# A change to a kernel

A Trainium2 kernel in raw Bass. Each change is traced through the code before it is run; then its result is given, and at the end why.

## The inputs

From the reference program:

~~~python
D_MODEL = 1024
BATCH = 1
SEQ = 256
DEPTH = 2
N_META = 16
D_CONV = 512
CONV_A_WIDTH = 3
DN_HEADS = 4
DN_HEAD_DIM = 128
DN_DIM = DN_HEADS * DN_HEAD_DIM
DN_CONV_WIDTH = 4
DN_CHUNK = 64
D_MIX = D_CONV + DN_DIM
IN_DIM = 3 * D_CONV + 4 * DN_DIM + 2 * DN_HEADS
SWA_HEADS = 16
SWA_KV_HEADS = 4
SWA_HEAD_DIM = 64
SWA_WINDOW = 128
SWA_BLOCK = 128
D_FF = 2816
FFN_CONV_WIDTH = 3
EPS = 1e-6
N_EVEN = (DEPTH + 1) // 2
N_ODD = DEPTH // 2
N_HEADS = 16
HEAD_DIM = D_MODEL // N_HEADS
D_FF_2 = 4 * D_MODEL
N_MIXERS = 2
N_A_LAYERS = (DEPTH + 1) // 2
N_B_LAYERS = DEPTH // 2
NUM_BUCKETS = 32
MAX_DISTANCE = 128
MOBA_BLOCK = 256
MOBA_TOPK = 3
MOBA_Q_CHUNK = 64
DSA_Q_LORA = 256
DSA_KV_LORA = 256
IDX_HEADS = 8
IDX_DIM = 64
DSA_TOPK_MAX = 256
DSA_Q_CHUNK = 128
DSA_IN_DIM = DSA_Q_LORA + DSA_KV_LORA + IDX_DIM + IDX_HEADS
NEG = -1e30
_drawn_inputs = setup_inputs
def setup_inputs(seed=0):
    out = dict(first_inputs(seed))
    for name, value in second_inputs(seed + 1).items():
        if name != "x":
            out[name + "_2"] = value
    return out
def setup_inputs(seed=0):
    import zlib
    import numpy as np
    out = dict(_drawn_inputs(seed))
    spreads = {}
    factors = {'swa_q_norm_w': 5.555,
     'swa_k_norm_w': 5.458,
     'swa_sinks': 8.0,
     'dsa_g_q_2': 3.002,
     'dsa_g_kv_2': 4.969}
    for name, (base, spread) in spreads.items():
        noise = np.random.default_rng([zlib.crc32(name.encode()), seed]).standard_normal(out[name].shape)
        drawn = base * np.exp(spread * noise) if base else spread * noise
        out[name] = __import__('jax').numpy.asarray(drawn.astype(out[name].dtype))
    for name, factor in factors.items():
        out[name] = (out[name] * factor).astype(out[name].dtype)
    return out
~~~

## The kernel

This version passes the check below. Parts that the changes do not touch are left out, as marked.

~~~python
from contextlib import ExitStack
import numpy as np
import concourse.bass as bass
from concourse import mybir
F32 = mybir.dt.float32
F32R = mybir.dt.float32r
ALU = mybir.AluOpType
ACT = mybir.ActivationFunctionType
AX_X = mybir.AxisListType.X
P = 128
D = 1024
KD = D // P
META = 16
SEQ = 256
T = META + SEQ
DFF = 2816
DFF2 = 4096
GATES = DFF // P
EPS = 1e-6
# ... lines 20 to 22 left out
HEADS = 16
HD = 64
# ... lines 25 to 38 left out
RING = 4
# ... lines 40 to 51 left out
    at, out = 0, {}
# ... lines 53 to 59 left out
    def __init__(self, name, tiles, chunks, per_tile, per_piece, piece0, tile0):
        self.name, self.tiles, self.chunks = name, tiles, chunks
        self.per_tile, self.per_piece = per_tile, per_piece
        self.piece0, self.tile0 = piece0, tile0
        self.pieces = tiles * per_tile // per_piece
        self.width = chunks * per_piece // per_tile * P
def plan():
    out, piece, tile = {}, 0, 0
    for name, tiles, chunks, per_tile, per_piece in LINEARS:
# ... lines 69 to 75 left out
def build(nc, x_t, weights, params_d, consts_d, rel_scratch, out_t):
    ctx = ExitStack()
    with ctx:
        sems = {}
        def S(name):
            if name not in sems:
                sems[name] = ctx.enter_context(nc.semaphore(name))
            return sems[name]
# ... lines 84 to 86 left out
        top, where = [0], {}
        def place(at, name, shape, dt=F32):
            n = 1
            for s in shape[1:]:
                n *= s
            assert at + n <= words, (name, at + n, words)
            return nc.alloc_sbuf_tensor_at(name, shape, dt, offset=base + 4 * at), at + (n + 7) // 8 * 8
# ... lines 94 to 104 left out
        y_hi = sb("y_hi", [P, KD, T], F32R)
        y_lo = sb("y_lo", [P, KD, T], F32R)
# ... lines 107 to 114 left out
        cb = sb("cb", [P, 2, T])
        sg = sb("sg", [P, 2, T])
        vr = sb("vr", [P, 2, T])
        av = sb("av", [P, 2, T])
        small = sb("small", [P, 64])
        relv = sb("relv", [HEADS, VLEN])
        u_at = top[0]
        u_end = words
        a_hi, at = place(u_at, "a_hi", [P, GATES, T], F32R)
        a_lo, _ = place(at, "a_lo", [P, GATES, T], F32R)
        m_hi, at = place(u_at, "m_hi", [P, DFF2 // P, SEQ], F32R)
        m_lo, _ = place(at, "m_lo", [P, DFF2 // P, SEQ], F32R)
        def U(specs, at):
            out = []
            for name, shape in specs:
                t, at = place(at, name, shape)
                out.append(t)
            assert at <= u_end, (specs[-1][0], at, u_end)
            return out
        def sb_alias(name, shape, over):
            return place(where[over.name], name, shape)[0]
# ... lines 136 to 138 left out
        def prm_col(name, j=0, n=P):
            a = PARAM_AT[name][0] + j
            return prm[0:n, a:a + 1] if isinstance(a, int) else prm[0:n, bass.ds(a, 1)]
        bank = [ctx.enter_context(nc.psum_tensor(f"bank{i}", [P, 512], F32)) for i in range(8)]
        ident = C("ident")
# ... lines 144 to 148 left out
        evac_done = S("evac_done")
        x_hi_ready, x_lo_ready = S("x_hi_ready"), S("x_lo_ready")
        y_hi_ready, y_lo_ready = S("y_hi_ready"), S("y_lo_ready")
# ... lines 152 to 155 left out
        part_loaded = [S(f"part_loaded{i}") for i in range(KD // 2)]
# ... lines 157 to 161 left out
        Y0 = {"mix_out": 0, "swa_out": 8, "moba_out": 16, "dsa_q": 24, "dsa_out": 28}
# ... lines 163 to 196 left out
        def act_round(act, g, i=0, step=RING):
            if g >= END_PIECE:
                return
            slot, turn = at_piece(g, i, step)
            act.wait_ge(landed[slot], 16 * (g // RING + 1) + i * (16 * step // RING))
            if g >= RING:
                act.wait_ge(piece_used, g - RING + 1 + i * step)
            nc.scalar.activation(w_hi[:, slot, 0:WIDTHS[g]], raw[:, slot, 0:WIDTHS[g]],
                                 ACT.Copy).then_inc(hi_ready, 1)
        def dve_rest(dve, g, i=0, step=RING):
            if g >= END_PIECE:
                return
            slot, _ = at_piece(g, i, step)
            dve.wait_ge(hi_ready, g + 1 + i * step)
            nc.vector.tensor_tensor(w_lo[:, slot, 0:WIDTHS[g]], raw[:, slot, 0:WIDTHS[g]],
                                    w_hi[:, slot, 0:WIDTHS[g]].bitcast(F32),
                                    ALU.subtract).then_inc(lo_ready, 1)
# ... lines 214 to 226 left out
        def pe_tile(pe, lin, t, i=0, step=0, ready=None, part=None):
# ... lines 228 to 259 left out
        def pe_linear(pe, name, tiles=None):
# ... lines 261 to 403 left out
            def low(j, i):
                dve.wait_ge(a_hi_ready, a0 + j + 1 + 2 * i)
                nc.vector.tensor_tensor(a_lo[:, j + 2 * i, c0:], av[:, j % 2, c0:],
                                        a_hi[:, j + 2 * i, c0:].bitcast(F32),
                                        ALU.subtract).then_inc(a_lo_ready, 1)
# ... lines 409 to 475 left out
        sqb, _ = place(squares_at, "sqb", [P, 8, T])
        kd, _ = place(squares_at + 2 * 3 * 512, "kd", [P, 3, 512])
        oT = place(where[y_hi.name] + 4 * T, "oT", [P, 4, T])[0]
        pb, _ = place(u_at + 12 * T + 3 * 4 * T, "pb", [P, 2, 512])
        state, _ = place(squares_at + 3 * 3 * 512, "state", [P, 2, 4, P])
        xm, _ = place(u_at + 8 * T, "xm", [P, 2, 512])
        xt, _ = place(u_at + 12 * T + 2 * 4 * T, "xt", [P, 2, 512])
        rr, at = place(where[y_lo.name] + 4 * T, "rr", [P, 512])
        vn, _ = place(at, "vn", [P, 512])
        gates_at = squares_at + 5 * 3 * 512 + 2 * T
        xm0, _ = place(gates_at, "xm0", [META, 4 * META])
        pb0, _ = place(gates_at + T, "pb0", [META, 4 * META])
        xt0, _ = place(gates_at + 2 * T, "xt0", [META, 4 * META])
# ... lines 489 to 541 left out
            def slot(t, i):
                def read_out():
                    wait_tile(dve, lin, t, i, 4)
                    nc.vector.tensor_tensor(gb[:, t % 2, IN_UP:], tile_bank(lin, t)[:, 0:T], rstd[:],
                                            ALU.mult).then_inc(evac_done, 1)
                dve_rest(dve, lin.piece0 + t + AHEAD, i, 4)
                if t == 0:
                    dve_rstd(dve, name)
                    read_out()
                else:
                    conv(t - 1, i, nothing, read_out, nothing)
# ... lines 553 to 719 left out
        def act_mix(act, name):
# ... lines 721 to 725 left out
            def slot(t, i):
                act_round(act, lin.piece0 + t + AHEAD, i, 4)
                if t == 0:
                    act_std(act, name)
                else:
                    tap3(t - 1, i)
                if t > 1:
                    silu(t - 2, i)
# ... lines 734 to 771 left out
            nc.scalar.activation(l2s[:], bank[5][0:8, 0:T], ACT.Sqrt, bias=eps[0:8, 0:1],
                                 scale=1.0).then_inc(S("l2_std"), 1)
# ... lines 774 to 792 left out
            for i, (x, n) in enumerate(ROWS):
# ... lines 794 to 798 left out
                for hd in range(4):
                    hs = slice(hd * P, (hd + 1) * P)
                    ins = nc.scalar.activation(
                        (bv if x == 8 else kd)[0:c, n, hs], bank[4 - 4 * (i % 2)][0:c, hs], ACT.Copy,
                        scale=colsb[0:c, n, 32 + hd:33 + hd] if x == 8 else kdc[0:c, n, hd:hd + 1])
# ... lines 804 to 826 left out
            nc.scalar.activation(l2s[0:4, :], bank[5][0:4, 0:T], ACT.Sqrt, bias=eps[0:4, 0:1],
                                 scale=1.0 / P).then_inc(S("on_std"), 1)
# ... lines 829 to 879 left out
        def pe_mix(pe, name):
# ... lines 881 to 895 left out
            for n, (t0, c) in enumerate(CH):
                tr = nc.tensor.transpose(bank[6][0:c, n * 36:(n + 1) * 36], ba[0:36, t0:t0 + c],
                                         ident[0:36, 0:36])
            tr.then_inc(S("cols_ps"), 1)
# ... lines 900 to 923 left out
            for i, (x, n) in enumerate(ROWS):
# ... lines 925 to 927 left out
                for hd in range(4):
                    tr = nc.tensor.transpose(bank[4 - 4 * (i % 2)][0:c, hd * P:(hd + 1) * P],
                                             qkv[:, x + hd, t0:t0 + c], ident)
                tr.then_inc(S("rows_done"), 1)
# ... lines 932 to 1016 left out
            side(15)
            pe.wait_ge(S("on_ready"), 1)
            for hd in range(4):
# ... lines 1020 to 1026 stand in the diff
                self.q, self.k, self.v = q, k, v
                self.bias_a, self.bias_b, self.scale = bias_a, bias_b, scale
                self.sm, self.pt, self.st = tiles
                signals = (("scores", 2), ("max", 4), ("negmax", 2), ("exp", 4), ("rec", 2), ("p", 4),
                           ("turned", 2), ("pt", 2), ("o", 1))
                self.s = {k: S(f"pair_{k}") for k, _ in signals}
                self.before = {k: paired.get(k, 0) for k, _ in signals}
                for k, per_pair in signals:
                    paired[k] = self.before[k] + per_pair * HEADS // 2
# ... lines 1036 to 1042 stand in the diff
        SCORE_BANKS = (bank[2], bank[3])
# ... lines 1044 to 1057 stand in the diff
                u = 2 * p + j
                at.wait(pe, "p", 2 * u + 2)
                if p:
                    at.wait(pe, "pt", 2 * p - 1 + j)
                for dst, c in ((0, at.c0 + at.first), (P, at.first), (2 * P, at.first + P)):
                    tr = nc.tensor.transpose(TURN_BANKS[j][:, dst:dst + P], at.slot(u)[:, c:c + P], ident)
# ... lines 1064 to 1094 stand in the diff
                sink = prm_col("sinks", u) if at.extra else GONE
                nc.vector.tensor_scalar(at.st[:, u, 2:4], at.st[:, u, 0:2], sink, -1.0, ALU.max,
                                        ALU.mult).then_inc(at.s["negmax"], 1)
        def pair_norm(dve, at, p):
            for j in range(2):
                u = 2 * p + j
                at.wait(dve, "exp", 2 * u + 2)
                nc.vector.reciprocal(at.st[:, u, 6:8], at.st[:, u, 4:6]).then_inc(at.s["rec"], 1)
                at.wait(dve, "rec", u + 1)
                if at.first:
                    nc.vector.tensor_tensor(
                        smx[:, p % 2, :, HD * j:HD * j + META],
                        at.slot(u)[:, 0:2 * at.c0].rearrange("p (x c) -> p x c", x=2)[:, :, 0:META],
                        at.st[:, u, 6:8].unsqueeze(2).to_broadcast([P, 2, META]), ALU.mult)
                for x, c0, w in at.parts():
                    c0, w = c0 + at.first, w - at.first
                    nc.vector.tensor_scalar(at.slot(u)[:, c0:c0 + w], at.slot(u)[:, c0:c0 + w],
                                            at.st[:, u, 6 + x:7 + x], None,
# ... lines 1113 to 1119 stand in the diff
                u = 2 * p + j
                at.wait(act, "negmax", u + 1)
                for x, c0, w in at.parts():
                    nc.scalar.activation(at.slot(u)[:, c0:c0 + w + at.extra], at.slot(u)[:, c0:c0 + w + at.extra],
                                         ACT.Exp, bias=at.st[:, u, 2 + x:3 + x],
                                         accum_out=at.st[:, u, 4 + x:5 + x]).then_inc(at.s["exp"], 1)
        def pair_copies(act, at, p):
            for j in range(2):
                at.wait(act, "turned", 2 * p + j + 1)
                nc.scalar.activation(at.pt[:, p % 2, j, :], TURN_BANKS[j][:, 0:3 * P],
# ... lines 1130 to 1136 stand in the diff
        (qs, sqr, vrow, sm_s, pt_s, ptx, st_s, ks4, kr4, smm, ptm, mst, vmbd, kbd, msv, rqv, msm, rqm,
         halves, sel4, smx) = U([
            ("qs", [P, 12, T]), ("sqr", [P, 3, T]), ("vrow", [P, 2, 256]), ("sm_s", [P, 4, SM_W]),
            ("pt_s", [P, 2, 2, 3 * P]), ("ptx", [P, 2, 2 * P]), ("st_s", [P, HEADS, 8]), ("ks4", [4, T]),
# ... lines 1141 to 1152 left out
        SWA_EARLY = 6
        SWA0 = LIN["swa_in"].tile0
        META_IN = bank[(SWA0 + 10) % 2]
        META_OUT = bank[(SWA0 + 11) % 2]
        def swa_square(t):
            return sqr[:, (t + 2) % 3, :]
        def dve_swa(dve, name):
            lin = LIN[name]
            def tile(t):
                wait_tile(dve, lin, t)
                nc.vector.tensor_tensor(qs[:, SWA_AT[t], :], tile_bank(lin, t)[:, 0:T], rstd[:],
                                        ALU.mult).then_inc(evac_done, 1)
# ... lines 1165 to 1176 left out
            nc.vector.reciprocal(kr4[:], ks4[:]).then_inc(S("swa_dve"), 1)
# ... lines 1178 to 1214 left out
            for p in range(SWA_STEPS):
# ... lines 1216 to 1229 left out
                if p == 7:
# ... lines 1231 to 1233 left out
                    nc.vector.tensor_tensor(
                        y_lo[:, :, 0:META], META_OUT[:, P:2 * P].rearrange("p (t q) -> p t q", q=META),
                        y_hi[:, :, 0:META].bitcast(F32), ALU.subtract).then_inc(S("meta_dve"), 1)
        def act_swa(act, name):
            lin = LIN[name]
            def squares_mean(t):
                act.wait_ge(S("rq_sum"), t + 1)
                nc.scalar.activation(msm[:, 2 * t:2 * t + 2], bank[7][0:META, 64 + 2 * t:66 + 2 * t], ACT.Copy,
                                     bias=EPS, scale=1.0 / HD).then_inc(S("ms_ready"), 1)
                nc.scalar.activation(msv[:, 4 * t:4 * t + 4], bank[7][:, 4 * t:4 * t + 4], ACT.Copy, bias=EPS,
                                     scale=1.0 / HD).then_inc(S("ms_ready"), 1)
# ... lines 1245 to 1249 left out
            nc.scalar.activation(ks4[:], bank[5][0:4, 0:T], ACT.Sqrt, bias=eps[0:4, 0:1],
                                 scale=1.0 / HD).then_inc(S("swa_act"), 1)
# ... lines 1252 to 1254 left out
            nc.scalar.activation(vrow[:].rearrange("p c v -> p (c v)"), bank[6][:],
                                 ACT.Copy).then_inc(S("swa_act"), 1)
# ... lines 1257 to 1320 left out
        def pe_swa(pe, name):
# ... lines 1322 to 1335 left out
            def extra_turn(p):
# ... lines 1337 to 1339 left out
                for dst, x in ((0, 1), (P, 0)):
                    tr = nc.tensor.transpose(bank[7][:, 2 * P + dst:2 * P + dst + P], smx[:, p % 2, x, :], ident)
# ... lines 1342 to 1359 left out
            for c in range(2):
                for f in range(2):
                    tr = nc.tensor.transpose(bank[6][:, 256 * c + P * f:256 * c + P * (f + 1)],
# ... lines 1363 to 1377 left out
            for p in range(SWA_STEPS):
# ... lines 1379 to 1400 left out
                if p == 7:
                    pe.wait_ge(S("meta_dve"), 3)
                    for t in range(HEADS // 2):
                        tr = nc.tensor.transpose(META_OUT[:, META * t:META * (t + 1)],
# ... lines 1405 to 1418 left out
        MOBA_EARLY = 7
# ... lines 1420 to 1430 left out
        def dve_moba(dve, name):
            lin = LIN[name]
            def tile(t):
                wait_tile(dve, lin, t)
                dst, n = qm[:, 8 * (t % 3) + t // 3, :], SEQ
# ... lines 1436 to 1465 left out
        def act_moba(act, name):
# ... lines 1467 to 1473 left out
            for p in range(HEADS // 2):
# ... lines 1475 to 1479 left out
                nc.scalar.activation(vrow_m[:, :, p * P:(p + 1) * P],
                                     bank[7][:, 0:SEQ].rearrange("p (c k) -> p c k", c=2),
                                     ACT.Copy).then_inc(S("mv_ready"), 1)
# ... lines 1483 to 1490 left out
        def pe_moba(pe, name):
            lin = LIN[name]
            out = LIN["moba_out"]
            def value_turn(p):
                pe.wait_ge(evac_done, lin.tile0 + 3 * p + 3)
                if p:
                    pe.wait_ge(S("mv_ready"), p)
                for c in range(2):
                    tr = nc.tensor.transpose(bank[7][:, c * P:(c + 1) * P],
                                             qm[:, 16 + p, c * P:(c + 1) * P], ident)
                tr.then_inc(S("mv_turned"), 1)
            def early(c):
                pe.wait_ge(y_lo_ready, Y0["moba_out"] + c + 1)
            pe_linear(pe, name, 3)
            for p in range(HEADS // 2):
                t = 3 * p + 3
                pe.wait_ge(evac_done, lin.tile0 + 3 * p + 2)
# ... lines 1508 to 1516 left out
                else:
                    pe_tile(pe, out, 0, ready=early, part=(0, MOBA_EARLY))
                    moba.wait(pe, "max", 2 * HEADS)
# ... lines 1520 to 1531 left out
        def dve_mlp(dve, name):
            lin = LIN[name]
            def low(t, i):
                dve.wait_ge(a_hi_ready, ACT0[name] + t + 1 + 4 * i)
                nc.vector.tensor_tensor(m_lo[:, t + 4 * i, :], av[:, t % 2, 0:SEQ],
                                        m_hi[:, t + 4 * i, :].bitcast(F32),
                                        ALU.subtract).then_inc(a_lo_ready, 1)
            def slot(t, i):
                dve_rest(dve, lin.piece0 + t + AHEAD, i, 4)
                if t == 0:
                    dve_rstd(dve, name)
                wait_tile(dve, lin, t, i, 4)
                nc.vector.scalar_tensor_tensor(out=vr[:, t % 2, 0:SEQ], in0=tile_bank(lin, t)[:, 0:SEQ],
                                               scalar=0.0, in1=rstd[:, 0:SEQ], op0=ALU.max,
                                               op1=ALU.mult).then_inc(evac_done, 1)
                if t:
                    low(t - 1, i)
            mlp_rounds(dve, lin, slot)
            low(lin.tiles - 1, 0)
        def act_mlp(act, name):
            lin = LIN[name]
            def slot(t, i):
                act_round(act, lin.piece0 + t + AHEAD, i, 4)
                if t == 0:
                    act_std(act, name)
                else:
                    squares(t - 1, i)
            def squares(t, i):
                act.wait_ge(evac_done, lin.tile0 + t + 1 + 4 * i)
                nc.scalar.activation(av[:, t % 2, 0:SEQ], vr[:, t % 2, 0:SEQ],
                                     ACT.Square).then_inc(S("mlp_sq"), 1)
                nc.scalar.activation(m_hi[:, t + 4 * i, :], vr[:, t % 2, 0:SEQ],
# ... lines 1564 to 1579 stand in the diff
        DSA_EARLY = 5
        dsa = Pairs(
            "dsa", "dsa_out", 2 * P, P, 0, 0,
# ... lines 1583 to 1590 stand in the diff
                dve.wait_ge(S("c_std_ready"), g + 1)
                nc.vector.reciprocal(c_rec[:, 2 * g:2 * g + 2],
                                     c_std[:, 2 * g:2 * g + 2]).then_inc(S("c_rec_ready"), 1)
# ... lines 1594 to 1608 stand in the diff
                    dve_rstd(dve, name)
                wait_tile(dve, lin, t)
                nc.vector.tensor_tensor(ds_[:, t, :], tile_bank(lin, t)[:, 0:SEQ], rstd[:, 0:SEQ],
                                        ALU.mult).then_inc(evac_done, 1)
                if t == 3:
                    reciprocals(0)
# ... lines 1615 to 1629 stand in the diff
                dve.wait_ge(S("relu_done"), hd + 1)
                for x, (c0, w, w0) in enumerate(groups):
                    prev = (C("causal")[:, 2 * P - w:2 * P] if hd == 0 else score[:, c0:c0 + w])
                    if hd:
                        dve.wait_ge(S("score_done"), 2 * hd - 1 + x)
                    nc.vector.scalar_tensor_tensor(
                        out=score[:, c0:c0 + w], in0=rl[:, hd % 4, c0:c0 + w],
                        scalar=head_w[:, w0 + hd:w0 + hd + 1], in1=prev, op0=ALU.mult,
# ... lines 1638 to 1645 stand in the diff
                    else:
                        dve.wait_ge(S("taken"), 2 * r - 1 + x)
                    nc.vector.max(top8[:, 8 * x:8 * x + 8], score[:, c0:c0 + w]).then_inc(S("top8"), 1)
                for x, (c0, w, _) in enumerate(groups):
                    dve.wait_ge(S("top8"), 2 * r + 1 + x)
                    nc.vector.match_replace(score[:, c0:c0 + w], top8[:, 8 * x:8 * x + 8],
                                            score[:, c0:c0 + w], GONE).then_inc(S("taken"), 1)
# ... lines 1653 to 1684 stand in the diff
                    act.wait_ge(S("c_ready"), f + 1)
                    nc.scalar.activation(y_hi[:, f, META:T], ds_[:, f, :], ACT.Copy).then_inc(y_hi_ready, 1)
            def keep(lin, t, dst, scale=1.0):
                wait_tile(act, lin, t)
                nc.scalar.activation(dst, tile_bank(lin, t)[:, 0:SEQ], ACT.Copy,
                                     scale=scale).then_inc(evac_done, 1)
            def queries(*tiles):
                for t in tiles:
                    keep(q, t, qq[:, t - 4, :], HD ** -0.5)
            def relus(*heads):
                for hd in heads:
                    act.wait_ge(S("idx_done"), hd + 1)
                    if hd >= 4:
                        act.wait_ge(S("score_done"), 2 * hd - 6)
                    nc.scalar.activation(rl[:, hd % 4, :], bank[4 + hd % 4][:, 0:3 * P],
                                         ACT.Relu).then_inc(S("relu_done"), 1)
            for t in range(6):
                act_round(act, lin.piece0 + t + AHEAD)
                if t == 0:
                    act_std(act, name)
                if t == 3:
                    deviations(0)
                if t == 4:
                    high(0)
            deviations(1)
# ... lines 1710 to 1726 stand in the diff
                if t % 4 == 3:
                    act_round(act, v.piece0 + 2 + t // 4)
            act_round(act, v.piece0 + 4)
            act.wait_ge(piece_used, v.piece0 + 2)
            for b in range(4):
                ins = nc.scalar.activation(vrow_d[:, b // 2, 512 * (b % 2):512 * (b % 2 + 1)], bank[4 + b][:],
                                           ACT.Copy)
                if b % 2:
                    ins.then_inc(evac_done, 1)
            for p in range(HEADS // 2 + 2):
# ... lines 1737 to 1740 left out
                if p > 1:
                    pair_high(act, dsa, p - 2)
        def pool_dsa(pool, name):
            lin = LIN[name]
            for f in range(4):
# ... lines 1746 to 1778 stand in the diff
                    for c0, w, g in ((0, 2 * P, 1), (2 * P, P, 0)):
                        for j in range(2):
                            if hd >= 4 and g:
                                pe.wait_ge(S("relu_done"), hd + j - 3)
                            r = slice(HD * j, HD * j + HD)
                            mm = nc.tensor.matmul(bank[4 + (hd + j) % 4][:, c0:c0 + w],
                                                  qq[r, 8 + hd // 2, P * g:P * (g + 1)], ds_[r, 4, 0:w],
                                                  start=True, stop=True)
                            if g == 0:
                                mm.then_inc(S("idx_done"), 1)
            pe_linear(pe, name, 3)
            sums(0)
            pe_tile(pe, lin, 3)
# ... lines 1792 to 1794 left out
            pe_tile(pe, lin, 5)
            for c in range(2):
                pe.wait_ge(y_lo_ready, Y0["dsa_q"] + c + 1)
# ... lines 1798 to 1822 stand in the diff
                pe.wait_ge(lo_ready, g + 1)
                for b in range(4):
                    tok, cs = META + P * (b // 2), slice(512 * (b % 2), 512 * (b % 2 + 1))
                    xh, xl = y_hi[:, 2 + c, tok:tok + P], y_lo[:, 2 + c, tok:tok + P]
                    nc.tensor.matmul(bank[4 + b][:], xh, w_hi[:, slot, cs], start=(c == 0), stop=False)
                    nc.tensor.matmul(bank[4 + b][:], xl, w_hi[:, slot, cs], start=False, stop=False)
                    mm = nc.tensor.matmul(bank[4 + b][:], xh, w_lo[:, slot, cs], start=False, stop=(c == 1))
                mm.then_inc(piece_used, 1)
# ... lines 1831 to 1861 stand in the diff
            for c in range(KD):
                nc.vector.scalar_tensor_tensor(out=fin[:, c, :], in0=h[:, c, META:T],
                                               scalar=prm_col("final", c), in1=rstd[:, 0:SEQ],
# ... lines 1865 to 1886 left out
        def _(sp):
            def load(lin, g, i=0):
                slot, turn = at_piece(g, i, RING)
                if g >= RING:
                    sp.wait_ge(lo_ready, g - RING + 1 + i * RING)
                sp.dma_start(raw[:, slot, 0:lin.width],
                             weights[lin.name][g - lin.piece0 + i * RING]).then_inc(landed[slot], 16)
            for name in ORDER:
                lin = LIN[name]
                g = lin.piece0
                if lin is LIN["mix_in"]:
                    load(lin, g)
                    for c in range(0, KD, 2):
                        sp.dma_start(h[:, c:c + 2, :], x_t[c:c + 2].rearrange("c p t -> p c t")
                                     ).then_inc(part_loaded[c // 2], 16)
# ... lines 1902 to 1930 left out
        def _(act):
# ... lines 1932 to 1934 left out
            for c in range(KD):
                act.wait_ge(part_loaded[c // 2], 16)
# ... lines 1937 to 1945 left out
        def _(dve):
# ... lines 1947 to 1950 left out
            for c in range(KD):
                dve.wait_ge(part_loaded[c // 2], 16)
# ... lines 1953 to 1958 left out
            nc.vector.tensor_tensor(acc[:], sqb[:, 0, :], sqb[:, 1, :], ALU.add).then_inc(acc_done, 1)
# ... lines 1960 to 1964 left out
        def _(pe):
# ... lines 1966 to 1969 left out
        def _(pool):
# ... lines 1971 to 2000 left out
    for name, q0, n in (("swa1", META + P, T), ("swa0", META, META + P)):
# ... lines 2002 to 2024 left out
    at = [sum(sizes[:i]) for i in range(len(sizes) + 1)]
# ... lines 2026 to 2060 left out
        at, n = PARAM_AT[name]
# ... lines 2062 to 2096 left out
~~~

## The check

Each version is built for the chip and then run in the instruction-level simulator with its race detector on. The run must end, and the outputs must be finite and agree with the reference within bounds. A version can fail by a data race, a semaphore race, a deadlock, NaN or inf, wrong values, a read of memory that it has not written, or a refusal by the build. The simulator fills memory that was never written with NaN and refuses most reads of bytes that still belong to an earlier tile. The race detector takes semaphore waits and drains, with what follows from them, as order. Queue order serves between TensorE's matmuls and transposes, except in the row-tile case below; on another engine it does not order a compute instruction's write after an earlier compute instruction's read, whatever the distance. It also counts as data races, when nothing orders them, two engines on one PSUM bank and 32-partition quadrant, reads included; two matmuls from different row tiles of one tiling mode into one bank and quadrant; and two Pool instructions in which different Q7 cores both read or both write the same 16 partitions, the cores being counted from each operand's start partition. A wait on an engine's compute instruction covers its earlier compute instructions. Most reads of SBUF or PSUM bytes last written under another tensor's name are refused, padding included.

## Change 1, to the kernel above

~~~diff
--- before.py
+++ after.py
@@ -1020,7 +1020,9 @@
                 nc.tensor.matmul(bank[4 + hd][:, 0:T], ident[:, hd:hd + 1].to_broadcast([P, P]),
                                  l2r[:], start=True, stop=True).then_inc(S("on_bc"), 1)
         class Pairs:
-            def __init__(self, name, y, wa, wb, first, extra, q, k, v, bias_a, bias_b, scale, tiles):
+            def __init__(self, name, y, wa, wb, first, extra, q, k, v, bias_a, bias_b, scale, tiles,
+                         slots=4, score_banks=((bank[2], bank[3]),), outs=(bank[6],), masked=False):
+                self.slots, self.score_banks, self.outs, self.masked = slots, score_banks, outs, masked
                 self.name, self.y, self.wa, self.wb = name, y, wa, wb
                 self.first, self.extra = first, extra
                 self.c0 = wa + extra
@@ -1036,7 +1038,11 @@
             def wait(self, eng, signal, n):
                 eng.wait_ge(self.s[signal], self.before[signal] + n)
             def slot(self, u):
-                return self.sm[:, u % 4, :]
+                return self.sm[:, u % self.slots, :]
+            def score_bank(self, u):
+                return self.score_banks[u // 2 % len(self.score_banks)][u % 2]
+            def out(self, p):
+                return self.outs[p % len(self.outs)]
             def parts(self):
                 return ((0, 0, self.wa), (1, self.c0, self.wb))
         paired = {}
@@ -1044,14 +1050,15 @@
         TURN_BANKS = (bank[4], bank[5])
         OUT_BANK = bank[6]
         def pair_scores(pe, at, p):
-            if p:
-                at.wait(pe, "max", 4 * p)
+            ahead = len(at.score_banks)
+            if p >= ahead:
+                at.wait(pe, "max", 4 * (p - ahead + 1))
             for g, c0, w in ((1, 0, at.wa), (0, at.wa, at.wb)):
                 for j in range(2):
                     r = slice(HD * j, HD * j + HD)
-                    mm = nc.tensor.matmul(SCORE_BANKS[j][:, c0:c0 + w], at.q(p, r, g), at.k(p, r, g),
-                                          start=True, stop=True)
-                    if g == 0:
+                    mm = nc.tensor.matmul(at.score_bank(2 * p + j)[:, c0:c0 + w], at.q(p, r, g), at.k(p, r, g),
+                                          start=True, stop=not at.masked)
+                    if g == 0 and not at.masked:
                         mm.then_inc(at.s["scores"], 1)
         def pair_turn(pe, at, p):
             for j in range(2):
@@ -1064,31 +1071,30 @@
                 tr.then_inc(at.s["turned"], 1)
         def pair_values(pe, at, p, extra=None):
             at.wait(pe, "pt", 2 * p + 2)
-            if p:
-                pe.wait_ge(y_lo_ready, Y0[at.y] + p)
+            if p >= len(at.outs):
+                pe.wait_ge(y_lo_ready, Y0[at.y] + p - len(at.outs) + 1)
             for chunk, src, q0, w in ((0, 0, 0, 2 * P), (1, 2 * P, P, P)):
                 for j in range(2):
                     r = slice(HD * j, HD * j + HD)
-                    mm = nc.tensor.matmul(OUT_BANK[r, q0:q0 + w], at.v(p, j, chunk),
+                    mm = nc.tensor.matmul(at.out(p)[r, q0:q0 + w], at.v(p, j, chunk),
                                           at.pt[:, p % 2, j, src:src + w], start=(chunk == 0),
                                           stop=(chunk == 1 and extra is None), skip_group_check=True)
             if extra is not None:
                 mm = extra(p)
             mm.then_inc(at.s["o"], 1)
-        def pair_reduce(dve, at, p, bias_ready=None):
+        def pair_reduce(dve, at, p):
             for j in range(2):
                 u = 2 * p + j
-                if p >= 2:
-                    at.wait(dve, "turned", 2 * (p - 1))
+                held = at.slots // 2
+                if p >= held:
+                    at.wait(dve, "turned", 2 * (p - held + 1))
                 if at.extra:
                     nc.vector.tensor_copy(at.slot(u)[:, at.wa:at.c0 + at.wb + 1:at.wb + 1],
                                           prm_col("sinks", u).to_broadcast([P, 2]))
                 at.wait(dve, "scores", u + 1)
-                if bias_ready is not None:
-                    bias_ready(p)
                 for (x, c0, w), src, bias in zip(at.parts(), (0, at.wa), (at.bias_a(u), at.bias_b(u))):
                     nc.vector.tensor_tensor_reduce(
-                        out=at.slot(u)[:, c0:c0 + w], in0=SCORE_BANKS[j][:, src:src + w], in1=bias,
+                        out=at.slot(u)[:, c0:c0 + w], in0=at.score_bank(u)[:, src:src + w], in1=bias,
                         scale=at.scale(u, x), scalar=GONE, op0=ALU.add, op1=ALU.max,
                         accum_out=at.st[:, u, x:x + 1]).then_inc(at.s["max"], 1)
                 at.wait(dve, "max", 2 * u + 2)
@@ -1113,7 +1119,7 @@
                                             ALU.mult).then_inc(at.s["p"], 1)
         def pair_low(dve, at, p):
             dve.wait_ge(y_hi_ready, Y0[at.y] + p + 1)
-            nc.vector.tensor_tensor(y_lo[:, p, META:T], OUT_BANK[:, 0:SEQ],
+            nc.vector.tensor_tensor(y_lo[:, p, META:T], at.out(p)[:, 0:SEQ],
                                     y_hi[:, p, META:T].bitcast(F32), ALU.subtract).then_inc(y_lo_ready, 1)
         def pair_exps(act, at, p):
             for j in range(2):
@@ -1130,7 +1136,7 @@
                                      ACT.Copy).then_inc(at.s["pt"], 1)
         def pair_high(act, at, p):
             at.wait(act, "o", p + 1)
-            nc.scalar.activation(y_hi[:, p, META:T], OUT_BANK[:, 0:SEQ], ACT.Copy).then_inc(y_hi_ready, 1)
+            nc.scalar.activation(y_hi[:, p, META:T], at.out(p)[:, 0:SEQ], ACT.Copy).then_inc(y_hi_ready, 1)
         SWA_AT = (8, 9, 0, 10, 11, 1, 2, 3, 4, 5, 6, 7)
         W0 = META + P
         SM_W = 2 * (T + 1)
@@ -1564,16 +1570,16 @@
                                      ACT.Square).then_inc(a_hi_ready, 1)
             mlp_rounds(act, lin, slot)
             squares(lin.tiles - 1, 0)
-        (ds_, qq, kk, vrow_d, bias_d, sm_d, pt_d, st_d, b2) = U([
+        (ds_, qq, kk, vrow_d, bias_d, sm_d, pt_d, st_d) = U([
             ("ds_", [P, 6, SEQ]), ("qq", [P, 12, SEQ]), ("kk", [P, 8, SEQ]), ("vrow_d", [P, 2, D]),
-            ("bias_d", [P, HEADS, 2 * P]), ("sm_d", [P, 4, 3 * P]), ("pt_d", [P, 2, 2, 3 * P]),
-            ("st_d", [P, HEADS, 8]), ("b2", [P, 4, 3 * P])], u_at)
+            ("bias_d", [P, HEADS, 2 * P]), ("sm_d", [P, 6, 3 * P]), ("pt_d", [P, 2, 2, 3 * P]),
+            ("st_d", [P, HEADS, 8])], u_at)
         sm_at = u_at + 26 * SEQ + 2 * D + HEADS * 2 * P
-        sqd, _ = place(sm_at + 12 * P, "sqd", [P, 4, SEQ])
+        sqd, _ = place(sm_at + 18 * P, "sqd", [P, 4, SEQ])
         rl, _ = place(sm_at, "rl", [P, 4, 3 * P])
         score = sb_alias("score", [P, 3 * P], vr)
-        pick = sb_alias("pick", [P, 3 * P], av)
-        diag = sb_alias("diag", [P, 2, 2, P], cb)
+        pick = place(where[av.name], "pick", [P, 3 * P], F32R)[0]
+        ident_r = place(where[sg.name], "ident_r", [P, P], F32R)[0]
         head_w = small[:, 8:24]
         top8 = small[:, 24:40]
         c_std, c_rec = small[:, 40:44], small[:, 44:48]
@@ -1583,8 +1589,10 @@
             lambda p, r, g: qq[r, p, P * g:P * (g + 1)],
             lambda p, r, g: kk[r, p, 0:P * (g + 1)],
             lambda p, j, chunk: vrow_d[:, chunk, (2 * p + j) * HD:(2 * p + j + 1) * HD],
-            lambda u: b2[:, u % 4, 0:2 * P], lambda u: b2[:, u % 4, 2 * P:3 * P], lambda u, x: 1.0,
-            (sm_d, pt_d, st_d))
+            lambda u: bias_d[:, u, :], lambda u: bias_d[:, u, P:2 * P], lambda u, x: 1.0,
+            (sm_d, pt_d, st_d), 6, ((bank[0], bank[1]), (bank[2], bank[3])), (bank[6], bank[7]), True)
+        def spread_of(g, tok):
+            return bank[4 + 2 * g + tok][:, 3 * P:4 * P]
         def dve_dsa(dve, name):
             lin, q, k, v = LIN[name], LIN["dsa_q"], LIN["dsa_k"], LIN["dsa_v"]
             def reciprocals(g):
@@ -1594,15 +1602,19 @@
             def normed(g):
                 dve.wait_ge(S("c_spread"), g + 1)
                 for f in (2 * g, 2 * g + 1):
-                    nc.vector.scalar_tensor_tensor(
-                        out=ds_[:, f, :], in0=ds_[:, f, :], scalar=prm_col("g_kv" if g else "g_q", f % 2),
-                        in1=bank[5][:, SEQ * g:SEQ * (g + 1)], op0=ALU.mult,
-                        op1=ALU.mult).then_inc(S("c_ready"), 1)
+                    for tok in range(2):
+                        cs = slice(P * tok, P * (tok + 1))
+                        ins = nc.vector.scalar_tensor_tensor(
+                            out=ds_[:, f, cs], in0=ds_[:, f, cs], scalar=prm_col("g_kv" if g else "g_q", f % 2),
+                            in1=spread_of(g, tok), op0=ALU.mult, op1=ALU.mult)
+                    ins.then_inc(S("c_ready"), 1)
+            def low(g):
                 for f in (2 * g, 2 * g + 1):
                     dve.wait_ge(y_hi_ready, Y0["dsa_q"] + f + 1)
                     nc.vector.tensor_tensor(y_lo[:, f, META:T], ds_[:, f, :],
                                             y_hi[:, f, META:T].bitcast(F32),
                                             ALU.subtract).then_inc(y_lo_ready, 1)
+            nc.vector.tensor_copy(ident_r[:], ident).then_inc(S("ident_ready"), 1)
             for t in range(6):
                 dve_rest(dve, lin.piece0 + t + AHEAD)
                 if t == 0:
@@ -1615,15 +1627,17 @@
                 if t == 4:
                     dve.wait_ge(evac_done, lin.tile0 + 2)
                     normed(0)
+                    low(0)
             reciprocals(1)
-            dve.wait_ge(S("w_turned"), 1)
-            nc.vector.tensor_copy(head_w, bank[4][:, 0:16]).then_inc(S("w_ready"), 1)
+            dve_rest(dve, k.piece0)
             for t in range(4):
                 wait_tile(dve, q, t)
                 nc.vector.tensor_copy(qq[:, 8 + t, :], tile_bank(q, t)[:, 0:SEQ]).then_inc(evac_done, 1)
+            dve.wait_ge(S("w_turned"), 1)
+            nc.vector.tensor_copy(head_w, bank[4][:, 384:400]).then_inc(S("w_ready"), 1)
             normed(1)
-            dve_rest(dve, k.piece0)
             dve_rest(dve, k.piece0 + 1)
+            low(1)
             dve.wait_ge(S("w_ready"), 1)
             groups = ((0, 2 * P, 8), (2 * P, P, 0))
             for hd in range(8):
@@ -1638,8 +1652,8 @@
                         op1=ALU.add).then_inc(S("score_done"), 1)
             dve_rest(dve, v.piece0)
             for r in range(TOPK // 8):
-                if r % 2 == 0:
-                    dve_rest(dve, v.piece0 + 1 + r // 2)
+                if r == 0:
+                    dve_rest(dve, v.piece0 + 1)
                 for x, (c0, w, _) in enumerate(groups):
                     if r == 0:
                         dve.wait_ge(S("score_done"), 15 + x)
@@ -1653,32 +1667,22 @@
             dve.wait_ge(S("taken"), TOPK // 4)
             nc.vector.tensor_scalar(pick[:], score[:], 0.5 * GONE, NEG, ALU.is_gt,
                                     ALU.mult).then_inc(S("pick_ready"), 1)
-            def bias_ready(p):
-                dve.wait_ge(S("b2_ready"), 2 * p + 2)
-            def diagonals(p):
-                for j in range(2):
-                    u = 2 * p + j
-                    dsa.wait(dve, "exp", 2 * u + 2)
-                    nc.vector.reciprocal(st_d[:, u, 6:8], st_d[:, u, 4:6]).then_inc(dsa.s["rec"], 1)
-                    dsa.wait(dve, "rec", u + 1)
-                    if p:
-                        dsa.wait(dve, "turned", 2 * p - 1 + j)
-                    nc.vector.tensor_tensor(
-                        diag[:, j, :, :], ident.unsqueeze(1).to_broadcast([P, 2, P]),
-                        st_d[:, u, 6:8].unsqueeze(2).to_broadcast([P, 2, P]),
-                        ALU.mult).then_inc(dsa.s["p"], 2)
-            for p in range(HEADS // 2 + 2):
+            for part in range(4):
+                dve.wait_ge(part_loaded[part], 32)
+            for p in range(HEADS // 2 + 3):
                 if p < HEADS // 2:
-                    pair_reduce(dve, dsa, p, bias_ready)
+                    pair_reduce(dve, dsa, p)
                 if 1 <= p <= HEADS // 2:
-                    diagonals(p - 1)
-                if p > 1:
-                    pair_low(dve, dsa, p - 2)
+                    pair_norm(dve, dsa, p - 1)
+                if p in (2, 3, 4):
+                    dve_rest(dve, v.piece0 + p)
+                if p > 2:
+                    pair_low(dve, dsa, p - 3)
         def act_dsa(act, name):
             lin, q, k, v = LIN[name], LIN["dsa_q"], LIN["dsa_k"], LIN["dsa_v"]
             def deviations(g):
                 act.wait_ge(S("c_sum"), g + 1)
-                nc.scalar.activation(c_std[:, 2 * g:2 * g + 2], bank[4][:, 16 + 2 * g:18 + 2 * g], ACT.Sqrt,
+                nc.scalar.activation(c_std[:, 2 * g:2 * g + 2], bank[6][:, 384 + 2 * g:386 + 2 * g], ACT.Sqrt,
                                      bias=eps[:, 0:1], scale=1.0 / (2 * P)).then_inc(S("c_std_ready"), 1)
             def high(g):
                 for f in (2 * g, 2 * g + 1):
@@ -1710,17 +1714,20 @@
             for part in range(4):
                 load_bias(act, bias_d, part * HEADS // 4, HEADS // 4, part_loaded[part])
             act_round(act, k.piece0)
+            act_round(act, k.piece0 + 1)
             act.wait_ge(evac_done, q.tile0 + 4)
-            queries(4, 5)
+            queries(4)
+            relus(0, 1)
             high(1)
-            queries(6, 7)
-            act_round(act, k.piece0 + 1)
-            relus(0, 1, 2, 3)
+            queries(5)
+            relus(2, 3)
+            queries(6)
+            relus(4, 5)
+            queries(7)
+            relus(6, 7)
             queries(8, 9)
-            relus(4, 5)
+            act_round(act, v.piece0)
             queries(10, 11)
-            relus(6, 7)
-            act_round(act, v.piece0)
             act_round(act, v.piece0 + 1)
             for t in range(8):
                 keep(k, t, kk[:, t, :])
@@ -1746,33 +1753,22 @@
                 pool.wait_ge(evac_done, lin.tile0 + f + 1)
                 nc.gpsimd.tensor_tensor(sqd[:, f, :], ds_[:, f, :], ds_[:, f, :],
                                         ALU.mult).then_inc(S("sqd_ready"), 1)
-            pool.wait_ge(S("pick_ready"), 1)
-            for p in range(HEADS // 2):
-                u = 2 * p
-                pool.wait_ge(part_loaded[p // 2], 32)
-                if p >= 2:
-                    dsa.wait(pool, "max", 4 * (p - 1))
-                for c0, w, k0 in ((0, 2 * P, 0), (2 * P, P, P)):
-                    nc.gpsimd.tensor_tensor(
-                        b2[:, u % 4:u % 4 + 2, c0:c0 + w], bias_d[:, u:u + 2, k0:k0 + w],
-                        pick[:, c0:c0 + w].unsqueeze(1).to_broadcast([P, 2, w]),
-                        ALU.add).then_inc(S("b2_ready"), 1)
         def pe_dsa(pe, name):
             lin, q, k, v = LIN[name], LIN["dsa_q"], LIN["dsa_k"], LIN["dsa_v"]
             def sums(g):
                 pe.wait_ge(S("sqd_ready"), 2 * g + 2)
                 for tok in range(2):
-                    at = 16 + 2 * g + tok
+                    at = 384 + 2 * g + tok
                     for f in range(2):
-                        mm = nc.tensor.matmul(bank[4][:, at:at + 1], sqd[:, 2 * g + f, P * tok:P * (tok + 1)],
+                        mm = nc.tensor.matmul(bank[6][:, at:at + 1], sqd[:, 2 * g + f, P * tok:P * (tok + 1)],
                                               C("ones")[:, 0:1], start=(f == 0), stop=(f == 1))
                 mm.then_inc(S("c_sum"), 1)
             def spread(g):
                 pe.wait_ge(S("c_rec_ready"), g + 1)
                 for tok in range(2):
                     at = 2 * g + tok
-                    mm = nc.tensor.matmul(bank[5][:, SEQ * g + P * tok:SEQ * g + P * (tok + 1)],
-                                          c_rec[:, at:at + 1].to_broadcast([P, P]), ident, start=True, stop=True)
+                    mm = nc.tensor.matmul(spread_of(g, tok), c_rec[:, at:at + 1].to_broadcast([P, P]), ident,
+                                          start=True, stop=True)
                 mm.then_inc(S("c_spread"), 1)
             def index_scores(*heads):
                 for hd in heads[::2]:
@@ -1798,25 +1794,23 @@
             for t in range(4):
                 pe_tile(pe, q, t)
             pe.wait_ge(evac_done, lin.tile0 + 6)
-            pe.wait_ge(S("c_std_ready"), 2)
+            pe.wait_ge(S("c_ready"), 2)
             for g in range(2):
-                tr = nc.tensor.transpose(bank[4][:, 8 * g:8 * (g + 1)], ds_[0:8, 5, P * g:P * (g + 1)],
+                tr = nc.tensor.transpose(bank[4][:, 384 + 8 * g:384 + 8 * (g + 1)], ds_[0:8, 5, P * g:P * (g + 1)],
                                          ident[0:8, 0:8])
             tr.then_inc(S("w_turned"), 1)
             spread(1)
-            for t in range(4, 8):
+            pe_tile(pe, q, 4)
+            pe.wait_ge(evac_done, q.tile0 + 4)
+            for t in range(5, 9):
+                index_scores(2 * t - 10, 2 * t - 9)
                 pe_tile(pe, q, t)
-            pe.wait_ge(evac_done, q.tile0 + 4)
-            pe.wait_ge(S("w_ready"), 1)
-            pe.wait_ge(S("c_ready"), 4)
-            index_scores(0, 1, 2, 3)
-            for t in range(8, 10):
-                pe_tile(pe, q, t)
-            index_scores(4, 5, 6, 7)
-            for t in range(10, 12):
+            for t in range(9, 12):
                 pe_tile(pe, q, t)
             pe_linear(pe, "dsa_k")
             pe.wait_ge(S("relu_done"), 8)
+            pe.wait_ge(S("w_ready"), 1)
+            pe.wait_ge(S("c_ready"), 4)
             for c in range(2):
                 g = v.piece0 + c
                 slot = g % RING
@@ -1831,31 +1825,33 @@
             out = LIN["dsa_out"]
             def early(c):
                 pe.wait_ge(y_lo_ready, Y0["dsa_out"] + c + 1)
-            def turn(p):
+            def masks(p):
+                pe.wait_ge(S("pick_ready"), 1)
                 for j in range(2):
-                    u = 2 * p + j
-                    dsa.wait(pe, "p", 2 * u + 2)
-                    if p:
-                        dsa.wait(pe, "pt", 2 * p - 1 + j)
-                    for dst, c, x in ((0, 2 * P, 1), (P, 0, 0), (2 * P, P, 0)):
-                        mm = nc.tensor.matmul(TURN_BANKS[j][:, dst:dst + P], dsa.slot(u)[:, c:c + P],
-                                              diag[:, j, x, :], start=True, stop=True)
-                    mm.then_inc(dsa.s["turned"], 1)
+                    nc.tensor.matmul(dsa.score_bank(2 * p + j)[:, 0:2 * P], ident_r[:], pick[:, 0:2 * P],
+                                     start=False, stop=True)
+                    nc.tensor.matmul(dsa.score_bank(2 * p + j)[:, 2 * P:3 * P], ident_r[:], pick[:, 2 * P:3 * P],
+                                     start=False, stop=True).then_inc(dsa.s["scores"], 1)
+            pe.wait_ge(S("ident_ready"), 1)
             pe.wait_ge(evac_done, k.tile0 + 8)
-            for p in range(HEADS // 2 + 2):
-                if p < HEADS // 2:
-                    pair_scores(pe, dsa, p)
-                if p == 0:
-                    pe.wait_ge(evac_done, v.tile0 + 2)
-                if p == HEADS // 2:
+            for p in range(2):
+                pair_scores(pe, dsa, p)
+            for p in range(2):
+                masks(p)
+            pe.wait_ge(evac_done, v.tile0 + 2)
+            for p in range(HEADS // 2):
+                if p + 2 < HEADS // 2:
+                    pair_scores(pe, dsa, p + 2)
+                    masks(p + 2)
+                pair_turn(pe, dsa, p)
+                if p:
+                    pair_values(pe, dsa, p - 1)
+                if p == 6:
                     pe_tile(pe, out, 0, ready=early, part=(0, DSA_EARLY))
-                if 1 <= p <= HEADS // 2:
-                    turn(p - 1)
-                if p > 1:
-                    if p == HEADS // 2 + 1:
-                        dsa.wait(pe, "max", 2 * HEADS)
-                        pe_tile(pe, out, 1, part=(0, DSA_EARLY))
-                    pair_values(pe, dsa, p - 2)
+                if p == 7:
+                    dsa.wait(pe, "max", 2 * HEADS)
+                    pe_tile(pe, out, 1, part=(0, DSA_EARLY))
+            pair_values(pe, dsa, HEADS // 2 - 1)
             pe_tile(pe, out, 2, part=(0, DSA_EARLY))
         def dve_final(dve):
             dve_rstd(dve, "final")
~~~

### Trace

1. The hunks in order.
 - `Pairs` gains `slots`, `score_banks`, `outs`, `masked`.
 - `pair_scores` takes two bank pairs, with `stop=not at.masked` and no `scores` increment when masked.
 - `pair_values`, `pair_low` and `pair_high` use `at.out(p)`. `pair_reduce` loses `bias_ready` and holds slots by `slots // 2`.
 - The DSA tiles lose `b2`, and `sm_d` grows to 6 slots. `pick` becomes F32R over `av`, `ident_r` is F32R over `sg`, and `diag` is gone.
 - Spreads move to columns 384:512 of banks 4 to 7. `c_sum` moves to bank 6 columns 384:388, and the turned head weights to bank 4 columns 384:400.
 - `dve_dsa`, `act_dsa` and `pe_dsa` are reordered. Pool's bias sum is gone, and `masks` adds `pick` by matmul.
 - The `w_ready` and `c_ready` 4 waits move from before `index_scores` to after `pe_linear(pe, "dsa_k")`.

2. Space and names. `b2` frees 4·384 = 1536 words and `sm_d` adds 2·384 = 768, so the region shrinks. `sqd` moves to `sm_at + 18 * P`, that is 2304 words past `sm_at`, taking 1024. The six `sm_d` slots are 2304 words, so `sqd` lies over `pt_d` (1536 words) and is written and read before it. `rl` lies over slots 0 to 3, as before. DVE writes `ident_r` at the head of `dve_dsa` and `pick` after `taken`. PE waits `ident_ready` and `pick_ready`. Both are written under their own names as F32R. Closed.

3. The slot ring. At p=3, `held` = 3 and `pair_reduce` waits `turned` 2·(3−3+1) = 2, which covers both heads of pair 0. At p=7 it waits 10, covering pairs 0 to 4; pair 7 reuses pair 4's slots 2 and 3 (u=14, 15; 14 % 6 = 2). Closed by that count.

4. Score and output banks. At p=2 `pair_scores` waits `max` 4·1 = 4, the four reduces of pair 0, before rewriting banks 0 and 1. At p=7 it waits 24, covering pair 5 on banks 2 and 3. `pair_values` at p=2 waits `y_lo_ready` base + 1, so pair 0's `pair_low` has read bank 6; at p=7 it waits base + 6, covering pair 5 on bank 7. These waits hold.

5. Could the new pipeline deadlock? In PE trip 6, `early` for chunk 4 needs `y_lo_ready` base + 5, from `pair_low(4)` in DVE trip 7. That trip first needs `scores` for u=15, given by `masks(7)` in PE trip 5, and `turned` 10, from PE trip 4. `pair_norm(6)` needs ACT's exps of pair 6, which need reduces already issued. `pair_values(4)` is in PE trip 5. No cycle shows. Part of ACT's loop is left out, though its `pair_high(act, dsa, p - 2)` is printed.

6. Head weights in bank 4. PE runs `transpose(bank[4][:, 384 + 8 * g:...])`, increments `w_turned`, then `spread(1)`, `pe_tile(pe, q, 4)`, `pe.wait_ge(evac_done, q.tile0 + 4)`, and `index_scores(0, 1)` at t=5. For hd=0, j=0 that last call writes `bank[4 + (hd + j) % 4][:, c0:c0 + w]`, which is bank 4 columns 0:256, on all 128 partitions. DVE evacuates q tiles 0 to 3, raising `evac_done` to `q.tile0 + 4`, and only then waits `w_turned` and reads `bank[4][:, 384:400]` into `head_w`. Does anything make PE wait for that read? Its signal is `w_ready`, and PE's wait on it now stands after `dsa_k`. The fourth evacuation increment precedes the read on DVE's queue, so waiting on it cannot cover the read.

7. Other paths for that order. Inside `index_scores` the only printed wait is on `relu_done`, for hd>=4 and g=1; hd=0 has none. `pe_tile` is partly left out, yet piece readiness cannot help: `dve_rest(dve, k.piece0)` and all earlier rests come before the head-weight read, and the next, `k.piece0 + 1`, belongs to a later linear. An evacuation wait for tile 4 concerns earlier tiles. ACT's `queries(4)` waits on evacuations, not on `w_ready`. No path remains. Disjoint columns do not help: the Trainium skill's PSUM page puts the collision unit at bank × 32-partition quadrant, and says different addresses in one bank still collide.

8. The same question for `normed(1)`. `spread_of(1, tok)` is banks 6 and 7, columns 384:512, read by DVE after `c_spread` 2. PE's trip t=6 issues `index_scores(2, 3)` into banks 6 and 7. Before it stand `index_scores(0, 1)` and `pe_tile(pe, q, 5)`, neither waiting on `c_ready` 4. ACT's `high(1)` waits `c_ready` 3 and 4, but after `relus(0, 1)`, and tile 5 needs neither `high(1)` nor `queries(5)`. ACT's `relus(0, 1)` also reads bank 4 with no order against the head-weight copy. These pairs are unordered too.

9. `normed(0)` and `sums`. The transposes into bank 4 wait `c_ready` 2, so the banks 4 and 5 spread reads are over. `spread(1)` into bank 6 waits `c_rec_ready` 2, which follows ACT's reads of the sums. Those waits close it.

10. The mask accumulation. Bank 0 in `pair_scores(0)` gets `start=True` on columns 0:256, then `start=True` on 256:384. By the Trainium skill, `first_mm` clears the written-bits of the whole 2 KiB bank on the written quadrants. The second start thus clears columns 0:256. `masks` then writes 0:256 with `start=False` over clear bits, so it overwrites the scores with `pick` instead of adding. The second query block would lose its scores: finite but wrong, and later than steps 6 to 8. Whether a group check objects to the second start is not settled by the printed lines.

11. Weighing. Step 10 also damages values, but it acts in the attention loop. Steps 6 to 8 come earlier, in the index scores, and exist on every schedule because no semaphore path joins PE's writes to DVE's reads. The version is expected to be stopped by a PSUM bank race, first on bank 4 between `index_scores(0, 1)` and the copy into `head_w`.

Verdict before the run: it fails with a data race (chance of passing: 5 in 100).

### Result

The version failed with a data race.

~~~text
PsumBankConflict: PSUM bank conflict (core 0): PE WRITE(bank4) and the earlier DVE READ(bank4) both use PSUM bank 4, partitions 0-31, and nothing orders them: the earlier instruction is DVE instruction #1302 and engine PE is only synchronized with DVE instructions through #1301.
Prior Instruction I-4959 : DVE TensorCopy wait:S[w_turned]>=1 out=[dt.float32@small_69_set+8:[[64, 128], [1, 16]]] in=[dt.float32@bank4_set+384:[[512, 128], [1, 16]]]  update:S[w_ready]++1
Current Instruction I-11764 :  PE Matmult wait:S[evac_done]>=243 out=[dt.float32@bank4_set:[[512, 128], [1, 256]]] in=[dt.float32@ds__139_set+1024:[[1536, 64], [1, 256]], dt.float32@qq_140_set+2176:[[3072, 64], [1, 128]]] start_tensor_calc=True stop_tensor_calc=True tile_size=(64, 128) tile_position=(0, 0) 
  F
~~~

## Trying a fix

Step 6: PE's bank4 matmul waits only `evac_done` 243, covering DVE through #1301; `head_w`'s copy is #1302. Step 8 has the same gap. PE needs `w_ready` and `c_ready` 4 before `index_scores`. Step 10's written-bits need mask and scores grouped per column range, mask first.

~~~diff
--- before.py
+++ after.py
@@ -1057,7 +1057,10 @@
                 for j in range(2):
                     r = slice(HD * j, HD * j + HD)
-                    mm = nc.tensor.matmul(at.score_bank(2 * p + j)[:, c0:c0 + w], at.q(p, r, g), at.k(p, r, g),
-                                          start=True, stop=not at.masked)
-                    if g == 0 and not at.masked:
+                    dst = at.score_bank(2 * p + j)[:, c0:c0 + w]
+                    if at.masked:
+                        nc.tensor.matmul(dst, ident_r[:], pick[:, c0:c0 + w], start=True, stop=False)
+                    mm = nc.tensor.matmul(dst, at.q(p, r, g), at.k(p, r, g),
+                                          start=not at.masked, stop=True)
+                    if g == 0:
                         mm.then_inc(at.s["scores"], 1)
         def pair_turn(pe, at, p):
@@ -1803,4 +1806,6 @@
             pe_tile(pe, q, 4)
             pe.wait_ge(evac_done, q.tile0 + 4)
+            pe.wait_ge(S("w_ready"), 1)
+            pe.wait_ge(S("c_ready"), 4)
             for t in range(5, 9):
                 index_scores(2 * t - 10, 2 * t - 9)
@@ -1810,6 +1815,4 @@
             pe_linear(pe, "dsa_k")
             pe.wait_ge(S("relu_done"), 8)
-            pe.wait_ge(S("w_ready"), 1)
-            pe.wait_ge(S("c_ready"), 4)
             for c in range(2):
                 g = v.piece0 + c
@@ -1826,22 +1829,13 @@
             def early(c):
                 pe.wait_ge(y_lo_ready, Y0["dsa_out"] + c + 1)
-            def masks(p):
-                pe.wait_ge(S("pick_ready"), 1)
-                for j in range(2):
-                    nc.tensor.matmul(dsa.score_bank(2 * p + j)[:, 0:2 * P], ident_r[:], pick[:, 0:2 * P],
-                                     start=False, stop=True)
-                    nc.tensor.matmul(dsa.score_bank(2 * p + j)[:, 2 * P:3 * P], ident_r[:], pick[:, 2 * P:3 * P],
-                                     start=False, stop=True).then_inc(dsa.s["scores"], 1)
             pe.wait_ge(S("ident_ready"), 1)
+            pe.wait_ge(S("pick_ready"), 1)
             pe.wait_ge(evac_done, k.tile0 + 8)
             for p in range(2):
                 pair_scores(pe, dsa, p)
-            for p in range(2):
-                masks(p)
             pe.wait_ge(evac_done, v.tile0 + 2)
             for p in range(HEADS // 2):
                 if p + 2 < HEADS // 2:
                     pair_scores(pe, dsa, p + 2)
-                    masks(p + 2)
                 pair_turn(pe, dsa, p)
                 if p:
~~~

`w_ready` and `c_ready` 4 follow DVE's reads of banks 4, 6 and 7, and neither needs an index score, so no cycle arises. Each masked range becomes one closed group, mask then scores; a later start clears bits only of finished columns. Pairs 0 and 1 now wait for `pick_ready`, which needs no attention score. The remaining risk lies in mixed F32R and F32 accumulation, different tile sizes in a group, and left-out bank assignments of the output tiles. Chance of passing: 70 in 100.

The patched version passed the check.

The run confirms that the two waits order the bank reads; the regrouping had no run of its own, and the patched version was not run on a chip. The patch cures the race, but `c_ready` 4 is needed only before `index_scores(2, 3)`. Neither the grouping nor "mask first" is needed: `start=False` on the second score matmul of each bank would also keep the bits, with the masks added afterwards and `stop=True` left to the last mask matmul of each bank. Given up: scores of pairs 0 and 1 ahead of `pick_ready`.

## Why change 1 failed

The deciding rule, in the check and on the Trainium skill's PSUM page alike, is the unit of bank and 32-partition quadrant. The earlier kernel waited for `w_ready` 1 and `c_ready` 4 before the first `index_scores`, and that protected both reads. A chip would be harmed whenever two such accesses overlap in time: the page has them raise `PSUM_COLLISION`, with colliding reads mostly wrong (not run).

The trace in hindsight. The forecast before the first run was right, and step 6 decided it. Step 7 leaned on the left-out body of `pe_tile` and on `AHEAD`; the message settles that nothing there orders the pair.

Step 8's second race, banks 6 and 7 under `normed(1)`, was not reached by the first run. The patched version lacks it, since `c_ready` 4 now stands before every index score. Step 10's fault was not reached either. The patched version removes it: each column range gets its mask with `start=True` and then its scores with `start=False, stop=True`, so the second start clears the bits of a range that is already finished. What the fault alone does to the values was not run.

To carry over. When a wait is moved past a matmul that writes a PSUM bank, check every other engine's read or write in the same bank and 32-partition quadrant: an evacuation count covers the other engine only up to the instruction that raises it, and separate columns give no protection.
